# Start-up of the front phase: column and row transposes, the first modulation block and the first four activation turns rescheduled across PE, ACT and DVE

A Trainium2 kernel in raw Bass, reviewed for correctness before it was run.

## The reference

~~~python
import jax, jax.numpy as jnp
from jax import lax
import numpy as np
D_MODEL = 1024
BATCH = 1
SEQ = 256
DEPTH = 1
DEC_BATCH = 1
DEC_SEQ = 2048
PAST_LEN = 256
GRID_W = 64
N_HEADS_A = 8
HEAD_DIM = 64
W_A = N_HEADS_A * HEAD_DIM
W_B = 512
CONV_K = 31
CONV_PAD = CONV_K // 2
WIN_R_MAX = 8
WIN_C = 16
EPS = 1e-6
PROJ_SPLITS = (W_A, 2 * W_A, 3 * W_A, 4 * W_A, 4 * W_A + 2 * W_B, 4 * W_A + 3 * W_B)
D_IN = 4 * W_A + 3 * W_B + 2 * D_MODEL
kernel_name = "gated_natten_conformer_prefix_diffusion"
def rmsnorm(x, g):
    xf = x.astype(jnp.float32)
    y = xf * lax.rsqrt(jnp.mean(xf * xf, axis=-1, keepdims=True) + EPS)
    return (y * g.astype(jnp.float32)).astype(x.dtype)
def layernorm(x, g, b):
    xf = x.astype(jnp.float32)
    mu = jnp.mean(xf, axis=-1, keepdims=True)
    var = jnp.mean(jnp.square(xf - mu), axis=-1, keepdims=True)
    y = (xf - mu) * lax.rsqrt(var + EPS)
    return (y * g.astype(jnp.float32) + b.astype(jnp.float32)).astype(x.dtype)
def context_attention(q, k, v):
    s = jnp.einsum('bqhd,bkhd->bhqk', q, k).astype(jnp.float32) * (HEAD_DIM ** -0.5)
    p = jax.nn.softmax(s, axis=-1).astype(v.dtype)
    o = jnp.einsum('bhqk,bkhd->bqhd', p, v)
    return o.reshape(q.shape[0], q.shape[1], W_A)
def neighbourhood_attention(q, k, v, ck, cv, table):
    B, L, H, Dh = q.shape
    rows = L // GRID_W
    wr = min(WIN_R_MAX, rows)
    r = jnp.arange(rows)
    r0 = jnp.clip(r - wr // 2, 0, rows - wr)
    band = r0[:, None] + jnp.arange(wr)[None, :]
    cq = jnp.arange(GRID_W)
    c0 = jnp.clip(cq - WIN_C // 2, 0, GRID_W - WIN_C)
    col_ok = (cq[None, :] >= c0[:, None]) & (cq[None, :] < c0[:, None] + WIN_C)
    dr = band - r[:, None] + (WIN_R_MAX - 1)
    dc = jnp.clip(cq[None, :] - cq[:, None] + (WIN_C - 1), 0, 2 * WIN_C - 2)
    bias = table[:, dr[:, None, :, None], dc[None, :, None, :]]
    qg = q.reshape(B, rows, GRID_W, H, Dh)
    kb = k.reshape(B, rows, GRID_W, H, Dh)[:, band]
    vb = v.reshape(B, rows, GRID_W, H, Dh)[:, band]
    scale = Dh ** -0.5
    s_win = jnp.einsum('brchd,brkwhd->bhrckw', qg, kb).astype(jnp.float32) * scale
    s_win = s_win + bias.astype(jnp.float32)[None]
    s_win = jnp.where(col_ok[:, None, :], s_win, -jnp.inf)
    s_win = s_win.reshape(B, H, rows, GRID_W, wr * GRID_W)
    s_ctx = jnp.einsum('brchd,bshd->bhrcs', qg, ck).astype(jnp.float32) * scale
    p = jax.nn.softmax(jnp.concatenate([s_win, s_ctx], axis=-1), axis=-1).astype(v.dtype)
    p_win = p[..., :wr * GRID_W].reshape(B, H, rows, GRID_W, wr, GRID_W)
    p_ctx = p[..., wr * GRID_W:]
    o = jnp.einsum('bhrckw,brkwhd->brchd', p_win, vb) + jnp.einsum('bhrcs,bshd->brchd', p_ctx, cv)
    return o.reshape(B, L, H * Dh)
def conv_branch(glu, dw_w, dw_b, ln_g, ln_b):
    a, b = jnp.split(glu, 2, axis=-1)
    u = a * jax.nn.sigmoid(b)
    u = lax.conv_general_dilated(u, dw_w[:, None, :], window_strides=(1,),
                                 padding=[(CONV_PAD, CONV_PAD)],
                                 dimension_numbers=('NWC', 'WIO', 'NWC'),
                                 feature_group_count=W_B) + dw_b
    return jax.nn.silu(layernorm(u, ln_g, ln_b))
def mixer_layer(x, mod, rms_g, w_in, b_in, dw_w, dw_b, ln_g, ln_b, w_proj_a, w_proj_b, w_out, attend):
    shift, scale, gate = jnp.split(mod, 3, axis=-1)
    h = rmsnorm(x, rms_g) * (1 + scale) + shift
    q, k, v, z_a, glu, z_b, gates = jnp.split(h @ w_in + b_in, PROJ_SPLITS, axis=-1)
    B, L, _ = x.shape
    q = q.reshape(B, L, N_HEADS_A, HEAD_DIM)
    k = k.reshape(B, L, N_HEADS_A, HEAD_DIM)
    v = v.reshape(B, L, N_HEADS_A, HEAD_DIM)
    y_a = attend(q, k, v) * jax.nn.silu(z_a)
    y_b = conv_branch(glu, dw_w, dw_b, ln_g, ln_b) * jax.nn.silu(z_b)
    g_a, g_b = jnp.split(jax.nn.sigmoid(gates), 2, axis=-1)
    m = g_a * (y_a @ w_proj_a) + g_b * (y_b @ w_proj_b)
    return x + gate * (m @ w_out), k, v
def setup_inputs(seed: int = 0) -> dict:
    key = jax.random.key(seed)
    ks = jax.random.split(key, 20)
    n = jax.random.normal
    f32 = jnp.float32
    return {
        "x_prompt": n(ks[0], (BATCH, SEQ, D_MODEL), f32),
        "x_sample": n(ks[1], (DEC_BATCH, DEC_SEQ, D_MODEL), f32),
        "cache_k": n(ks[2], (DEC_BATCH, DEPTH, PAST_LEN, N_HEADS_A, HEAD_DIM), f32),
        "cache_v": n(ks[3], (DEC_BATCH, DEPTH, PAST_LEN, N_HEADS_A, HEAD_DIM), f32),
        "c": n(ks[4], (DEC_BATCH, D_MODEL), f32),
        "c_ctx": n(ks[5], (D_MODEL,), f32),
        "rms_g": 1.0 + 0.1 * n(ks[6], (DEPTH, D_MODEL), f32),
        "w_ada": 0.5 * D_MODEL ** -0.5 * n(ks[7], (DEPTH, D_MODEL, 3 * D_MODEL), f32),
        "b_ada": 0.01 * n(ks[8], (DEPTH, 3 * D_MODEL), f32),
        "w_in": D_MODEL ** -0.5 * n(ks[9], (DEPTH, D_MODEL, D_IN), f32),
        "b_in": 0.01 * n(ks[10], (DEPTH, D_IN), f32),
        "rel_bias": 0.1 * n(ks[11], (DEPTH, N_HEADS_A, 2 * WIN_R_MAX - 1, 2 * WIN_C - 1), f32),
        "dw_w": CONV_K ** -0.5 * n(ks[12], (DEPTH, CONV_K, W_B), f32),
        "dw_b": 0.01 * n(ks[13], (DEPTH, W_B), f32),
        "ln_g": 1.0 + 0.1 * n(ks[14], (DEPTH, W_B), f32),
        "ln_b": 0.01 * n(ks[15], (DEPTH, W_B), f32),
        "w_proj_a": W_A ** -0.5 * n(ks[16], (DEPTH, W_A, D_MODEL), f32),
        "w_proj_b": W_B ** -0.5 * n(ks[17], (DEPTH, W_B, D_MODEL), f32),
        "w_out": D_MODEL ** -0.5 * n(ks[18], (DEPTH, D_MODEL, D_MODEL), f32),
        "final_g": 1.0 + 0.1 * n(ks[19], (D_MODEL,), f32),
    }
def reference(x_prompt, x_sample, cache_k, cache_v, c, c_ctx, rms_g, w_ada, b_ada, w_in, b_in,
              rel_bias, dw_w, dw_b, ln_g, ln_b, w_proj_a, w_proj_b, w_out, final_g):
    x = x_prompt
    ks, vs = [], []
    for l in range(DEPTH):
        mod_ctx = jax.nn.silu(c_ctx) @ w_ada[l] + b_ada[l]
        x, k, v = mixer_layer(x, mod_ctx, rms_g[l], w_in[l], b_in[l], dw_w[l], dw_b[l], ln_g[l], ln_b[l],
                              w_proj_a[l], w_proj_b[l], w_out[l], context_attention)
        ks.append(k)
        vs.append(v)
    y_prompt = rmsnorm(x, final_g)
    state_k = jnp.stack(ks, axis=1)
    state_v = jnp.stack(vs, axis=1)
    z = x_sample
    for l in range(DEPTH):
        mod_lat = (jax.nn.silu(c) @ w_ada[l] + b_ada[l])[:, None, :]
        attend = lambda q, k, v, l=l: neighbourhood_attention(q, k, v, cache_k[:, l], cache_v[:, l], rel_bias[l])
        z, _, _ = mixer_layer(z, mod_lat, rms_g[l], w_in[l], b_in[l], dw_w[l], dw_b[l], ln_g[l], ln_b[l],
                              w_proj_a[l], w_proj_b[l], w_out[l], attend)
    y_sample = rmsnorm(z, final_g)
    return (y_prompt, y_sample, state_k, state_v)
_drawn_inputs = setup_inputs
def setup_inputs(seed=0):
    import zlib
    import numpy as np
    out = dict(_drawn_inputs(seed))
    spreads = {}
    factors = {'cache_k': 8.0,
     'cache_v': 7.398,
     'b_ada': 4.474,
     'b_in': 6.309,
     'rel_bias': 64.0,
     'dw_b': 8.0,
     'ln_g': 7.644,
     'ln_b': 64.0}
    for name, (base, spread) in spreads.items():
        noise = np.random.default_rng([zlib.crc32(name.encode()), seed]).standard_normal(out[name].shape)
        drawn = base * np.exp(spread * noise) if base else spread * noise
        out[name] = __import__('jax').numpy.asarray(drawn.astype(out[name].dtype))
    for name, factor in factors.items():
        out[name] = (out[name] * factor).astype(out[name].dtype)
    return out
~~~

## The kernel before

This version passed the check below.

Parts that the change does not touch are left out, as marked.

~~~python
from contextlib import ExitStack
import numpy as np
import concourse.bass as bass
from concourse import mybir
F32 = mybir.dt.float32
F32R = mybir.dt.float32r
BF16 = mybir.dt.bfloat16
ALU = mybir.AluOpType
ACT = mybir.ActivationFunctionType
AX_X = mybir.AxisListType.X
ds = bass.ds
P = 128
D = 1024
KC = D // P
LAT, CTX = 2048, 256
TOK = LAT + CTX
HEADS, DH = 8, 64
WA = WB = 512
TAPS, PAD = 31, 15
GRID, ROWS = 64, 32
WIN_R, WIN_C = 8, 16
EPS = 1e-6
# ... lines 23 to 27 left out
D_IN = G0 + 2 * D
R_BIN, R_DWB, R_LNG, R_LNB, R_RMS, R_BADA, R_C = 0, 44, 48, 52, 56, 64, 88
R_END = R_C + 2 * KC
CHUNKS = [(0, 512), (512, 512), (1024, 512), (1536, 512), (LAT, CTX)]
H = KC // 2
STEPS = [(c, k) for c in (0, 1, 4, 2, 3) for k in range(KC)]
STEP_AT = {s: i for i, s in enumerate(STEPS)}
TURNED_BY = [11, 12, 13, 14, 15, 16, 16, 16, 16]
GROUP_A = GROUP_B = None
HT_W = 8
RMS = [(0, 0, 2), (0, 2, 2), (1, 0, 2), (1, 2, 2), (4, 0, 2), (2, 0, 2), (2, 2, 2), (3, 0, 2), (3, 2, 2)]
RMS_AT = {(c, first): j for j, (c, first, _) in enumerate(RMS)}
OP_AT = {"A11": 0, "A12": 1, "S2": 2, "S1": 3, "S3": 4, "S4": 5, "A22": 6}
W_AT = {"B11": 0, "B21": 1, "T2": 2, "T1": 3, "T3": 4, "T4": 5, "B22": 6}
FACTORS = {"P1": ("A11", "B11"), "P2": ("A12", "B21"), "P6": ("S2", "T2"), "Q5": ("S1", "T1"), "P7": ("S3", "T3"),
           "P4": ("A22", "T4"), "Q3": ("S4", "B22")}
W_GROUPS = [(0, 2), (2, 4), (4, 6), (6, 7)]
GROUP_OF = {"P1": 1, "P2": 1, "P6": 2, "Q5": 2, "P7": 3, "P4": 3, "Q3": 4}
PART = {"C11": (0, 0), "C12": (1, 0), "C21": (0, 1), "C22": (1, 1)}
# ... lines 47 to 58 left out
FIRST, SECOND = pair_list()
PAIRS = FIRST + SECOND
NQ1, NQ = len(FIRST), len(PAIRS)
LAST_A, LAST_B = NQ - 2, NQ - 1
GLU_AT = [q for q, (kind, _, _) in enumerate(PAIRS) if kind == "glu"]
UNITS = [(0, 0), (1, 0), (2, 0), (0, 1), (1, 1), (2, 1), (3, 1), (3, 0)]
U1W, U2W = 2 * PAD + 1024 - PAD, 2 * PAD + 1024 + PAD + CTX + PAD
C1W, C2W = U1W - 2 * PAD, U2W - 2 * PAD
U_CTX = 2 * PAD + 1024 + PAD
# ... lines 68 to 101 left out
BLOCKS, CUNITS = context_list()
NB = len(BLOCKS)
CU_AT = {u: i for i, u in enumerate(CUNITS)}
ORDER = product_order()
CU0 = len(UNITS) + 7 * NQ1
MM_AT = {p: len(UNITS) + i + 1 + (len(CUNITS) if p[1] >= NQ1 else 0) for i, p in enumerate(ORDER)}
BLOCK_UNIT = [CU_AT[kind, n] for n, (kind, _) in enumerate(BLOCKS)]
CU_BANK = [(0, 2, 1, 3)[i % 4] for i in range(len(CUNITS))]
SLOT_OF_BLOCK = [(0, 5, 6, 1, 2, 3, 4)[n % 7] for n in range(36)] + [5, 6, 1, 2, 0, 4, 3, 5]
SLOT_BEFORE = [max([m for m in range(n) if SLOT_OF_BLOCK[m] == s], default=None) for n, s in enumerate(SLOT_OF_BLOCK)]
LOAD_AFTER = {n: [m for m in range(NB) if SLOT_BEFORE[m] == n] for n in range(NB)}
LAST_USE = {s: max(n for n in range(NB) if SLOT_OF_BLOCK[n] == s) for s in range(7)}
HALF_SLOTS = [0, 1, 6, 7, 4, 5, 2, 3, 8, 9]
# ... lines 115 to 145 left out
ACT_AT, SUM_AT = ({u: i + 1 for i, u in enumerate(seq)} for seq in copy_order())
def low_on_pool(q):
    return q >= 2 and q != NQ1 and PAIRS[q][0] != "q"
LOW_AT, DVE_LOWS, POOL_LOWS = {}, [0], [0]
# ... lines 150 to 208 left out
ROLES = {"q": ("hi", "lo"), "k": ("full", "hi", "lo"), "sk": ("out",), "ck": ("hi", "lo"), "v": ("full",), "sv": ("out",),
# ... lines 210 to 235 left out
def modulation(nc, io, cst, hT_hi, hT_lo):
    pl = front_plan()
    cx = context_plan([pl.at_context[s] for s in (5, 6, 7)])
    io.gate = nc.dram_tensor("gate_rows_dram", (2, D), F32, kind="Internal").ap()
    io.q_rows = nc.dram_tensor("q_rows", (HEADS, 2, DH, TOK), F32, kind="Internal").ap()
    io.k_hi, io.k_lo = (nc.dram_tensor(f"k_{h}_rows", (WA, KW), F32, kind="Internal").ap() for h in ("hi", "lo"))
    io.z_rows = nc.dram_tensor("z_rows", (HEADS, 2, DH, TOK // 2), F32, kind="Internal").ap()
    io.u_ctx = nc.dram_tensor("glu_context", (WB, CTX), F32, kind="Internal").ap()
    io.mem = mem = nc.sbuf_base - 2 * KC * HT_W * 4 - 4 * D
    io.stack = ctx = ExitStack()
    sem = lambda n: ctx.enter_context(nc.semaphore(n))
    def put(name, shape, at, dtype=F32):
        return nc.alloc_sbuf_tensor_at(name, shape, dtype, offset=mem + at)
    OP, HB = 16384, 8192
    WB_AT = [7 * OP, 7 * OP + 28672]
    RAW_AT = WB_AT[1] + 28672
    OUT_AT = RAW_AT + 8192
    HI_AT = OUT_AT + 5 * 2048
    ACC_AT = HI_AT + 3 * 2048
    U_AT = ACC_AT + 5248
    SQ_AT = U_AT + 5376
    SMALL_AT = SQ_AT + 2048
# ... lines 258 to 294 left out
    scale1, bias1 = put("scale1", [P, KC, 2], OUT_AT + 1024), put("scale_bias1", [P, KC], OUT_AT + 1024 + 64)
    taps = put("tap_rows", [P, P], OUT_AT + 1536)
    ada_row = put("ada_row", [P, 2, 512], OUT_AT + 2048)
    silu_wide, fold = put("silu_wide", [P, KC, 32], OUT_AT + 6144), put("fold_rows", [P, 2], OUT_AT + 7168)
    table_pad = put("table_pad", [HEADS, BT], U_AT)
    wada = [put(f"w_ada{i}", [P, 2, KC, 256], OP * o) for i, o in enumerate((4, 5, 6, 4))]
    wgate = put("w_gate", [P, KC, 256], HI_AT)
    gacc, grow = put("gate_acc", [P, 2, 256], HI_AT + 8192), put("gate_row", [1, 2, 256], HI_AT + 10240)
    gbias = put("gate_bias", [1, D], HI_AT + 12288)
    io.banks = banks = ctx.enter_context(nc.psum_tensor("banks", [P, 8, 512], F32))
    Z = banks[:, 4]
    ps_acc = banks[:, 5:8].rearrange("p a n -> p (a n)")
    ps_rows, ps_taps, ps_c = banks[:, 5, 0:R_C], banks[:, 6, 0:4 * TAPS], banks[:, 7, 0:2 * KC]
    ps_sum = [banks[:, 3], banks[:, 4]]
    ps_ada = [a.rearrange("p (h m g) -> p h m g", m=2, g=2) for a in (banks[:, 3, 0:8], banks[:, 4, 0:8])]
    ps_gate = banks[:, 7]
    start_in, rows_in = sem("start_in"), sem("rows_in")
    x_sem = {(c, f): sem(f"x_in{c}_{f}") for c, f in ((0, 0), (0, 2), (1, 0), (1, 2), (4, 0))}
    dve_set, tab_move = sem("constants_set"), sem("bias_table_moved")
    ada_in, gate_in, gb_in = [sem(f"weights_in{i}") for i in range(8)], sem("gate_in"), sem("gate_bias_in")
    cols_done, ada_out, ada_mm, ada_sum = sem("columns_done"), sem("rows_out"), sem("ada_turned"), sem("ada_sum")
    sq_done, rms_done, xn_done = sem("sq_done"), sem("rms_done"), sem("xn_done")
    tr_done, hf_done, hi_done, lo_done = sem("tr_done"), sem("hf_done"), sem("h_hi_done"), sem("h_lo_done")
    s_sum, s_hid, s_lod = sem("s_sums"), sem("s_hi_done"), sem("s_lo_done")
    w_in, w_t, w_hid, w_lod, w_low = sem("w_in"), sem("w_sums"), sem("w_hi_done"), sem("w_lo_done"), sem("w_lo_pool")
# ... lines 320 to 328 left out
    F_W, F_ONE, F_TR = 4, len(UNITS), 3
# ... lines 330 to 349 left out
    def slot_ap(q, part):
        return stg[:, c_slot(q, part)]
    def x_tile(c, t):
        if c == 0:
            return x_first[:, t]
# ... lines 355 to 360 left out
        return hf[(2 if c % 2 == 0 else 4) + k // H][:, k % H]
    def h_pair(c, k):
        if c == 4:
            return hc_hi[:, k], hc_lo[:, k]
        if c % 2 == 0:
            return a_hi[k // H][:, k % H], a_lo[k // H][:, k % H]
        if k >= H:
            return a_hi[6][:, k - H], a_lo[6][:, k - H]
        return a21_hi[:, k], a21_lo[:, k]
    def turn_place(s):
        c, k = STEPS[s]
        if c < 2:
            return banks[:, 5 + s % 3]
        if c == 4:
            return banks[:, 7, CTX * (k % 2):CTX * (k % 2) + CTX]
        return banks[:, 4 + 3 * (s % 2)]
    def turn_before(s):
        if s < 16:
            return s - 3 if s >= 3 else None
        if s < 24:
            return s - 1 if s >= 18 and s % 2 == 0 else None
        return s - 2 if s >= 26 else None
    def wait_c_free(eng, q, part):
        if q == LAST_B and part in ("C21", "C22"):
            wait_hi_read(eng, pl.last_hi[c_slot(q, part)])
            return
        back = 2 if part == "C12" else 1
        s = c_slot(q, part)
        if q < back:
            eng.wait_ge(out_d[s], pl.unit_total[s])
            return
# ... lines 392 to 485 left out
    def load_block(sp, n):
# ... lines 487 to 491 left out
        elif s == 3:
            sp.wait_ge(tr_done, F_TR + 24)
        elif s < 5:
            sp.wait_ge(mm, MM_AT[{1: "Q5", 2: "P7", 4: "Q3"}[s], NQ1 - 1])
# ... lines 496 to 508 left out
    def store_part(sp, q, part):
# ... lines 510 to 517 left out
        if kind == "z" or kind == "g":
# ... lines 519 to 522 left out
            if kind == "z" and col < ZA0 + WA:
                head = (col - ZA0) // DH
                for i in range(2):
                    sp.dma_start(io.z_rows[head + i, c % 2, :, 512 * (c // 2):512 * (c // 2) + 512],
                                 stg[DH * i:DH * i + DH, s]).then_inc(out_d[s], 16)
            else:
                sp.dma_start(io.proj[col:col + P, tok], stg[:, s]).then_inc(out_d[s], 16)
# ... lines 530 to 536 left out
        for i, (done, count, slot) in enumerate(((outs, pl.out_at[q, part], h), (lk, pl.hk_at[q, part], s))):
            sp.wait_ge(done, count)
            if kind == "q":
                head = (col - Q0) // DH
                for j in range(2):
                    sp.dma_start(io.q_rows[head + j, i, :, tok], stg_r[DH * j:DH * j + DH, slot].bitcast(F32)).then_inc(out_d[slot], 16)
            else:
                dst = (io.k_hi, io.k_lo)[i]
# ... lines 545 to 556 left out
    def load_u_ctx(sp, j):
        b = j - 4
        if b:
            sp.wait_ge(tap_done, TAPS * j)
        else:
            sp.wait_ge(u_pad, 2)
# ... lines 563 to 566 left out
    def store_unit(sp, i):
# ... lines 568 to 573 left out
        if kind in ("q", "k", "ck"):
            for j, r in enumerate(("hi", "lo")):
                h = half[r]
                if kind == "q":
                    head = (col - Q0) // DH
                    for e in range(2):
                        sp.dma_start(io.q_rows[head + e, j, :, LAT:TOK], xo_r[DH * e:DH * e + DH, h].bitcast(F32)).then_inc(xo_d[h], 16)
                else:
                    at = LAT if kind == "k" else TOK
# ... lines 583 to 586 left out
        if kind == "sk":
            sp.dma_start(io.state_k[:, col - K0:col - K0 + P].rearrange("(t p) d -> p t d", p=P), tiles).then_inc(xo_d[h], 16)
        elif kind == "sv":
            for dst in (io.v[LAT:TOK, col - V0:col - V0 + P], io.state_v[:, col - V0:col - V0 + P]):
                sp.dma_start(dst.rearrange("(t p) d -> p t d", p=P), tiles).then_inc(xo_d[h], 16)
        elif kind == "val":
            sp.dma_start(io.u_ctx[col - GA0:col - GA0 + P], xo[:, h]).then_inc(xo_d[h], 16)
# ... lines 594 to 601 left out
    def front_sync(sp, load_first):
        def load_ada(i):
            if i == 3:
                sp.wait_ge(ada_sum, 1)
            for h in range(2):
                col = h * D + 256 * i
# ... lines 608 to 618 left out
                sp.wait_ge(mm, len(UNITS))
                sp.wait_ge(tab_move, 16 + 16 * QC)
                sp.dma_start(gbias[:], io.b_ada[2 * D:3 * D].unsqueeze(0)).then_inc(gb_in, 16)
            col = 2 * D + 256 * g
            sp.dma_start(wgate[:], io.w_ada[:, col:col + 256].rearrange("(c p) n -> p c n", p=P)).then_inc(gate_in, 16)
        def store_gate(g):
            sp.wait_ge(grow_done, g + 1)
            sp.dma_start(io.gate[:, 256 * g:256 * g + 256].unsqueeze(0), grow[:]).then_inc(grow_out, 16)
        for r, a in ((0, io.c_ctx), (KC, io.c)):
            sp.dma_start(c_rows[r:r + KC, :], a.rearrange("(r p) -> r p", p=P)).then_inc(start_in, 16)
        sp.dma_start(cst.ident[:], io.ident).then_inc(start_in, 16)
        load_x(sp, 0, 0)
        load_x(sp, 0, 2)
        load_ada(0)
        load_first_w(0)
        load_ada(1)
        load_first_w(1)
        load_ada(2)
        load_first_w(2)
        load_ada(3)
        load_x(sp, 1, 0)
        load_x(sp, 1, 2)
        sp.wait_ge(dve_set, 2)
        pad3 = table_pad[:].rearrange("h (r c) -> h r c", c=BW_C)
        sp.dma_start(pad3[:, 4:19, 8:39], io.rel_bias).then_inc(tab_move, 16)
        load_first_w(3)
# ... lines 645 to 763 left out
    def front_pool(pool):
        pool.memset(half[:], -0.5).then_inc(rms_done, 1)
        pool.wait_ge(rms_done, 1)
        def inverse_root(j):
            c, first, w = RMS[j]
            t = slice(4 * c + first, 4 * c + first + w)
            pool.wait_ge(sq_done, 2 * j + 2)
            if j:
                pool.wait_ge(rms_done, 2 * j + 1)
            pool.tensor_scalar(tmp[:, 0:w], ssum[:, t], 1.0 / D, EPS, ALU.mult, ALU.add).then_inc(rms_done, 1)
            pool.wait_ge(rms_done, 2 * j + 2)
            pool.tensor_tensor(rstd[:, t], tmp[:, 0:w], half[:, 0:w], ALU.pow).then_inc(rms_done, 1)
        def key_low(q, part):
            if (q, part) not in pl.hk_at:
# ... lines 778 to 848 left out
    S_AT = {s: n + 1 for n, s in enumerate(("S1", "S2", "S3", "S4"))}
    def front_act(act, first_exponents):
# ... lines 851 to 853 left out
        act.dma_start(taps[0:4 * TAPS, :], io.dw_w.rearrange("k (b p) -> (k b) p", p=P)).then_inc(rows_in, 16)
        act.wait_ge(tr_done, 1)
        act.activation(silu_c[:], ps_c, ACT.Silu).then_inc(ada_out, 1)
        act.wait_ge(dve_set, 1)
        act.activation(silu_wide[:, :, 0:2], ps_c.rearrange("p (g k) -> p k g", g=2), ACT.Silu).then_inc(ada_out, 1)
        sq = [0]
        def row_of(i):
            act.wait_ge(ada_sum, i + 1)
            if i >= 2:
                act.wait_ge(ada_mm, i - 1)
            act.activation(ada_row[:, i % 2], ps_sum[i % 2], ACT.Copy).then_inc(ada_out, 1)
        def squares(c, t):
            if t % 2 == 0:
                act.wait_ge(*x_in[c, t])
            if sq[0]:
                act.wait_ge(sq_done, sq[0])
            act.activation(square[:], x_tile(c, t), ACT.Square, accum_out=ssum[:, 4 * c + t:4 * c + t + 1]).then_inc(sq_done, 1)
            sq[0] += 1
        def first_high(n):
            act.wait_ge(bw_in[n % 2], 16 * (n // 2 + 1))
            act.activation(fw_hi[n][:], fw_raw[n % 2][:], ACT.Copy).then_inc(bw_hid, 1)
        def modulate(s):
            c, k = STEPS[s]
            w, g = CHUNKS[c][1], 0 if c == 4 else 1
            if s < KC and s % 2 == 0:
                act.wait_ge(cols_done, 4 + 3 * (s // 2) + 3)
            act.wait_ge(tr_done, F_TR + s + (2 if c == 4 and s % 2 == 0 else 1))
            act.activation(h_f32(c, k), turn_place(s)[:, 0:w], ACT.Identity,
                           bias=cst.shift[:, k, g:g + 1], scale=cst.scale[:, k, g:g + 1]).then_inc(hf_done, 1)
        def evict_unit(u):
            n, c = UNITS[u]
# ... lines 885 to 888 left out
        def high(q, group):
# ... lines 890 to 896 left out
            if q == 0:
                act.wait_ge(tr_done, F_TR + KC)
            elif q == 1:
                act.wait_ge(mm, 6)
# ... lines 901 to 910 left out
            else:
                src = t_raw[b][:, a:e]
            act.activation(w_hi[b][:, a:e], src, ACT.Copy, scale=scale).then_inc(w_hid, 1)
        def s_high(g, i, half_of=None):
            op = (2, 3, 4, 5)[i]
# ... lines 916 to 918 left out
            part = slice(0, H) if half_of is None else slice(2 * half_of, 2 * half_of + 2)
            act.activation(a_hi[op][:, part], s_raw[op][:, part], ACT.Copy).then_inc(s_hid, 2 if half_of is None else 1)
        def first_part(q):
            kind, cols = cols_of(q)
# ... lines 923 to 925 left out
        def second_part(q):
            kind, cols = cols_of(q)
            wait_c_free(act, q, "C12")
            act.wait_ge(mm, MM_AT["P6", q])
            act.activation(part_ap(q, "C12"), result_ap(q, banks[:, q % 2]), ACT.Identity, bias=bias_of(kind, cols[1]), scale=-1.0).then_inc(copied, 1)
        def third_part(q):
            kind, cols = cols_of(q)
            wait_c_free(act, q, "C22")
            act.wait_ge(mm, MM_AT["P7", q])
            act.activation(part_ap(q, "C22"), result_ap(q, banks[:, q % 2]), ACT.Identity, bias=bias_of(kind, cols[1]), scale=-1.0).then_inc(copied, 1)
        def fourth_part(q):
            kind, cols = cols_of(q)
# ... lines 938 to 942 left out
        def key_high(q, part):
            wait_hi_free(act, q, part)
            wait_summed(act, q, part)
            act.activation(stg_r[:, pl.hi_slot[q, part]], slot_ap(q, part), ACT.Copy).then_inc(outs, 1)
        def finish_part(q, part):
            kind, cols = cols_of(q)
# ... lines 949 to 960 left out
        def value_copy(q, part):
# ... lines 962 to 964 left out
            act.wait_ge(vt, pl.vt_at[q, part])
            act.activation(stg[:, pl.hi_slot[q, part]], Z, ACT.Copy).then_inc(outs, 1)
        def conv_copy(j):
            w = C1W if j < 4 else C2W
            act.wait_ge(tap_done, TAPS * (j + 1))
            if j:
                act.wait_ge(conv_d, conv_out(j))
            else:
                act.wait_ge(gmm_done, 4)
            act.activation(acc_sb[:, 0:w], ps_acc[:, 0:w], ACT.Copy).then_inc(conv_c, 1)
        def block_high(n):
            s = SLOT_OF_BLOCK[n]
            act.wait_ge(bw_in[s], 16 * cw_count[n] + (32 if s < 2 else 0))
            act.activation(cw_hi[s][:], cw_raw[s][:], ACT.Copy, scale=scale_of(BLOCKS[n][0])).then_inc(bw_hid, 1)
        def evict_context(i):
            kind, n = CUNITS[i]
# ... lines 981 to 988 left out
                act.activation(xo[:, cx.half[i, "full"]], src, ACT.Identity, bias=bias_of(kind, col)).then_inc(one_out, 1)
            wait_half_free(act, i, role)
            dst = (xo_r if role == "hi" else xo)[:, cx.half[i, role]]
            if kind in ("sk", "ck", "sv"):
                op = act.activation(dst, src, ACT.Copy)
            else:
                op = act.activation(dst, src, func_of(kind), bias=bias_of(kind, col))
            op.then_inc(one_out, 1)
        squares(0, 0)
        squares(0, 1)
        squares(0, 2)
        squares(0, 3)
        row_of(0)
        first_high(0)
        modulate(0)
        modulate(1)
        row_of(1)
        first_high(1)
        modulate(2)
        modulate(3)
        first_high(2)
        row_of(2)
        modulate(4)
        modulate(5)
        row_of(3)
        squares(1, 0)
        squares(1, 1)
# ... lines 1016 to 1134 left out
        finish_part(b, "C22")
        finish_part(a, "C12")
        first_exponents()
        finish_part(b, "C12")
        fourth_part(a)
        fourth_part(b)
    def front_dve(dve, first_softens):
        dve.memset(silu_wide[:], 0.0).then_inc(dve_set, 1)
        dve.memset(table_pad[:], 0.0).then_inc(dve_set, 1)
        dve.memset(ones[:], 1.0).then_inc(dve_set, 1)
        dve.wait_ge(start_in, 48)
        dve.tensor_reduce(fold[:], cst.ident[:].rearrange("p (g c) -> p c g", g=4)[:, 0:2], AX_X, ALU.add).then_inc(dve_set, 1)
        dve.wait_ge(tr_done, 2)
        dve.tensor_copy(cst.cols[:, 0:R_C], ps_rows).then_inc(cols_done, 1)
        dve.wait_ge(tr_done, 3)
        dve.tensor_copy(cst.taps[:], ps_taps).then_inc(cols_done, 1)
        dve.wait_ge(cols_done, 2)
        dve.tensor_scalar(cst.qbias[:], cst.cols[:, 0:4], -DH ** -0.5, None, ALU.mult).then_inc(cols_done, 1)
        dve.tensor_scalar(bias1[:], cst.cols[:, R_BADA + KC:R_BADA + 2 * KC], 1.0, None, ALU.add).then_inc(cols_done, 1)
        def normalize(j, tiles=(0, 1)):
            c, first, n = RMS[j]
            dve.wait_ge(rms_done, 2 * j + 3)
            for t in tiles:
                x = x_tile(c, first + t)
                dve.tensor_scalar(x, x, rstd[:, 4 * c + first + t:4 * c + first + t + 1], None, ALU.mult).then_inc(xn_done, 1)
        def first_low(n):
            dve.wait_ge(bw_hid, n + 1)
            dve.tensor_tensor(fw_lo[n][:], fw_raw[n % 2][:], fw_hi[n][:].bitcast(F32), ALU.subtract).then_inc(bw_lod, 1)
        def coefficients(i):
            dve.wait_ge(ada_mm, i + 1)
            if i == 0:
                dve.wait_ge(cols_done, 4)
            k = slice(2 * i, 2 * i + 2)
            wide = lambda a: a.unsqueeze(2).to_broadcast([P, 2, 2])
            dve.tensor_tensor(scale1[:, k], ps_ada[i % 2][:, 1], wide(bias1[:, k]), ALU.add
                              ).then_inc(cols_done, 1)
            dve.tensor_tensor(cst.shift[:, k], ps_ada[i % 2][:, 0],
                              wide(cst.cols[:, R_BADA + 2 * i:R_BADA + 2 * i + 2]), ALU.add).then_inc(cols_done, 1)
            dve.wait_ge(cols_done, 4 + 3 * i + 1)
            dve.tensor_tensor(cst.scale[:, k], scale1[:, k], wide(cst.cols[:, R_RMS + 2 * i:R_RMS + 2 * i + 2]),
                              ALU.mult).then_inc(cols_done, 1)
        def split_high(s):
            c, k = STEPS[s]
# ... lines 1178 to 1187 left out
        def low(q, group):
# ... lines 1189 to 1191 left out
            if group in (0, 3):
                if q == 0:
                    dve.wait_ge(bw_lod, 4)
                    dve.wait_ge(tr_done, F_TR + KC)
                elif q >= 2 and q not in (NQ1, NQ1 + 1):
                    dve.wait_ge(mm, MM_AT[("P2", "", "", "Q3")[group], q - 2])
# ... lines 1198 to 1208 left out
        def operand_sum(g, name, part_of=None):
            part = slice(0, H) if part_of is None else slice(2 * part_of, 2 * part_of + 2)
            if name == "S1":
                dve.wait_ge(hf_done, 16 if g == 0 else 38 + 2 * part_of)
                dve.wait_ge(tr_done, F_TR + (16 if g == 0 else 40 if part_of else 38))
                op = dve.tensor_tensor(s_raw[3][:, part], hf[4][:, part], hf[5][:, part], ALU.subtract)
            elif name == "S2":
# ... lines 1216 to 1233 left out
        def sum_11(q):
            dve.wait_ge(mm, MM_AT["P2", q])
            dve.wait_ge(copied, ACT_AT["s1", q])
            dve.tensor_tensor(part_ap(q, "C11"), result_ap(q, Z), part_ap(q, "C11"), ALU.add).then_inc(summed, 1)
        def sum_12(q):
            dve.wait_ge(mm, MM_AT["Q3", q])
            dve.wait_ge(copied, ACT_AT["s2", q])
            dve.tensor_tensor(part_ap(q, "C12"), result_ap(q, banks[:, 2 + q % 2]), part_ap(q, "C12"), ALU.add).then_inc(summed, 1)
        def sum_22(q):
            dve.wait_ge(mm, MM_AT["Q5", q])
            dve.wait_ge(copied, ACT_AT["s3", q])
            dve.tensor_tensor(part_ap(q, "C22"), result_ap(q, banks[:, 2 + q % 2]), part_ap(q, "C22"), ALU.add).then_inc(summed, 1)
        def glu_second(q):
            j = GLU_AT.index(q)
# ... lines 1248 to 1251 left out
            if j:
                dve.wait_ge(tap_done, TAPS * j)
            dve.tensor_tensor(u_buf[:, at:at + 512], slot_ap(q, "C22"), slot_ap(q, "C21"), ALU.mult).then_inc(u_done, 1)
            b = j % 4
            if j < 4:
# ... lines 1257 to 1260 left out
        def glu_first(q):
# ... lines 1262 to 1264 left out
            dve.wait_ge(outs, pl.out_at[q, "C11"])
            dve.tensor_tensor(u_buf[:, at:at + 512], slot_ap(q, "C12"), glu_gate[:], ALU.mult).then_inc(u_done, 1)
        def tap(j, k):
            w, b = C1W if j < 4 else C2W, j % 4
# ... lines 1269 to 1277 left out
            else:
                dve.wait_ge(tap_done, TAPS * j + k)
                op = dve.scalar_tensor_tensor(dst, src, by, dst, ALU.mult, ALU.add)
            op.then_inc(tap_done, 1)
# ... lines 1282 to 1297 left out
        def gate_bias(g):
# ... lines 1299 to 1302 left out
            dve.tensor_tensor(grow[:], ps_gate[0:1].rearrange("p (e n) -> p e n", e=2),
                              gbias[:, 256 * g:256 * g + 256].unsqueeze(1).to_broadcast([1, 2, 256]), ALU.add).then_inc(grow_done, 1)
        def block_low(n):
            s, scale = SLOT_OF_BLOCK[n], scale_of(BLOCKS[n][0])
# ... lines 1307 to 1309 left out
        def evict_context(i):
# ... lines 1311 to 1315 left out
            if kind == "val":
# ... lines 1317 to 1319 left out
                dve.scalar_tensor_tensor(xo[:, cx.half[i, "out"]], src, bias_of(kind, col),
                                         xo[:, cx.half[CU_AT["gate", n - 1], "sig"]], ALU.add, ALU.mult).then_inc(one_dve, 1)
                return
            wait_half_free(dve, i, "lo")
            dve.wait_ge(one_out, cx.on_act[i])
            hi, lo = xo_r[:, cx.half[i, "hi"]].bitcast(F32), xo_r[:, cx.half[i, "lo"]]
            if kind == "ck":
                op = dve.tensor_tensor(lo, src, hi, ALU.subtract)
            else:
                op = dve.scalar_tensor_tensor(lo, src, bias_of(kind, col), hi, ALU.add, ALU.subtract)
            op.then_inc(one_dve, 1)
        normalize(0)
        normalize(1)
        coefficients(0)
        first_low(0)
        split(0)
        split(1)
        first_low(1)
        coefficients(1)
        split(2)
        split(3)
        first_low(2)
        coefficients(2)
        split(4)
        split(5)
        coefficients(3)
        split(6)
        normalize(2)
        split(7)
        normalize(3)
        first_low(3)
# ... lines 1351 to 1462 left out
    def front_pe(pe, first_scores):
        pe.wait_ge(start_in, 48)
        pe.transpose(ps_c, c_rows[:], cst.ident[0:2 * KC, 0:2 * KC]).then_inc(tr_done, 1)
        pe.wait_ge(ada_out, 2)
        pe.wait_ge(dve_set, 4)
        def ada_products(i):
            pe.wait_ge(ada_in[i], 32)
            if i >= 2:
                pe.wait_ge(cols_done, 4 + 3 * (i - 1))
            for r in range(KC // 4):
                for g in range(4):
                    last = pe.matmul(ps_sum[i % 2][32 * g:32 * g + 32], silu_wide[:, 4 * r + g], wada[i][:, :, 4 * r + g],
                                     start=(r == 0), stop=(r == KC // 4 - 1))
            last.then_inc(ada_sum, 1)
        def turn_row(i):
            pe.wait_ge(ada_out, 2 + i + 1)
            for h in range(2):
                for m in range(2):
                    at = 256 * h + P * m
                    last = pe.matmul(ps_ada[i % 2][:, h, m], ada_row[:, i % 2, at:at + P], fold[:], start=True, stop=True)
            last.then_inc(ada_mm, 1)
        tiles_before = {0: 4, 1: 8, 4: 10, 2: 14, 3: 18}
        def turn(s):
            c, k = STEPS[s]
            if k == 0:
                pe.wait_ge(xn_done, tiles_before[c])
            if turn_before(s) is not None:
                pe.wait_ge(hf_done, turn_before(s) + 1)
            elif s == 16:
                pe.wait_ge(grow_done, 4)
                pe.wait_ge(hf_done, 16)
            elif s == 24:
                pe.wait_ge(summed, SUM_AT["c11", NQ1 - 1])
                pe.wait_ge(hf_done, 24)
            for t in range(CHUNKS[c][1] // P):
                tr = pe.transpose(turn_place(s)[:, P * t:P * t + P], x_tile(c, t)[:, P * k:P * k + P], cst.ident[:])
            tr.then_inc(tr_done, 1)
        def unit_products(u, k):
            n, c = UNITS[u]
# ... lines 1502 to 1504 left out
            pe.matmul(out, fw_hi[n][:, k], lo, start=False, stop=False)
            op = pe.matmul(out, fw_lo[n][:, k], hi, start=False, stop=(k == KC - 1))
            if k == KC - 1:
                op.then_inc(mm, 1)
        def step(i, which):
            pe.wait_ge(lo_done, i + 1)
            for u in which:
                if i < KC:
                    pe.wait_ge(bw_lod, UNITS[u][0] + 1)
                elif i == KC and u >= 4:
                    pe.wait_ge(one_out, u - 3)
                unit_products(u, i % KC)
        pe.wait_ge(rows_in, 16 * 7)
        pe.transpose(ps_rows, rows[0:R_C, :], cst.ident[0:R_C, 0:R_C]).then_inc(tr_done, 1)
        pe.transpose(ps_taps, taps[0:4 * TAPS, :], cst.ident[0:4 * TAPS, 0:4 * TAPS]).then_inc(tr_done, 1)
        pe.wait_ge(cols_done, 2)
        for s in range(3):
            turn(s)
        ada_products(0)
        turn_row(0)
        ada_products(1)
        step(0, [0])
        step(1, [0])
        turn_row(1)
        turn(3)
        turn(4)
        step(0, [1])
        step(1, [1])
        step(2, [0, 1])
        turn(5)
        step(3, [0, 1])
        turn(6)
        ada_products(2)
        step(0, [2])
        step(1, [2])
        turn_row(2)
        step(2, [2])
        step(3, [2])
        ada_products(3)
        turn(7)
        step(4, [0, 1, 2])
        turn_row(3)
# ... lines 1547 to 1620 left out
        def turn_values(q, part):
# ... lines 1622 to 1631 left out
            for t in range(4):
                tr = pe.transpose(Z[:, P * t:P * t + P], stg[:, c_slot(q, part), P * t:P * t + P], cst.ident[:])
            tr.then_inc(vt, 1)
        def gate_matmul(g):
            pe.wait_ge(gchain, 16 * g + 16)
# ... lines 1637 to 1752 left out
QR, QC = 8, 16
BANDS = [(0, 12, 0), (4, 16, 1), (12, 16, 1), (20, 12, 2)]
SETS = [(0, 24, 0), (8, 32, 1), (24, 32, 1), (40, 24, 2)]
ROW_TYPES = [(4, 12), (0, 16), (0, 12)]
COL_TYPES = [(8, 24), (0, 32), (0, 24)]
BW_R, BW_C = 16, 47
BT = 24 * BW_C
ST = (QR - 1) * BW_C + BW_R * BW_C
MASKED = 1e30
LT = 16
TPH = LT + CTX // P
NG = 3
NT = HEADS * TPH
KW = TOK + CTX
# ... lines 1767 to 1771 left out
T_W = _o
# ... lines 1773 to 1786 left out
def attend(nc, io, cst):
    ctx = io.stack
    sem = lambda n: ctx.enter_context(nc.semaphore(n))
# ... lines 1790 to 1836 left out
    PAIRS = [(8 * e + b, 8 * e + 4 + b) for e in range(2) for b in range(4)] + [(LT, LT + 1)]
    PPH = len(PAIRS)
    TILES = [i for pair in PAIRS for i in pair]
    BODY = [(m // TPH, TILES[m % TPH]) for m in range(NT)]
# ... lines 1841 to 1861 left out
    TURN_BANK, TURNED_BEFORE, LN_AFTER = {}, {}, {}
# ... lines 1863 to 1878 left out
    Y_PARTS = [([0], 4), ([1], 8), ([2], 9)]
# ... lines 1880 to 2233 left out
MC = [(0, 256), (256, 512), (768, 512), (1280, 512), (1792, 512)]
NTOK = TOK // P
TILE_CHUNK = [0, 0] + [c for c in range(1, 5) for _ in range(4)]
RING = [4, 5, 0, 1, 2, 3]
OUT_BANKS = [6, 7, 4, 5, 0, 1, 2, 3]
OUT_TILES = list(range(14, NTOK)) + list(range(14))
PLAIN = 4
OUT_UNITS = [(0, 0), (0, 1), (1, 0), (1, 1), (2, 0), (2, 1), (3, 1), (3, 0)]
NU, NE = len(OUT_UNITS), (NTOK - PLAIN) // 2
BLOCK_PRODUCTS = [("P1", "A11", "B11"), ("P5", "S1", "T1"), ("P6", "S2", "T2"), ("P2", "A12", "B21"), ("P7", "S3", "T3"),
                  ("P3", "S4", "B22"), ("P4", "A22", "T4")]
OM_AT = {(n, e): NU + 7 * e + i + 1 for e in range(NE) for i, (n, _, _) in enumerate(BLOCK_PRODUCTS)}
PARTS = {"C11": (0, 0, "P2"), "C22": (1, 1, "P7"), "C12": (0, 1, "P3"), "C21": (1, 0, "P4")}
Z_AT = {(part, e): NU + 4 * e + i + 1 for e in range(NE) for i, part in enumerate(PARTS)}
SLOT_TILE = {"A11": 0, "S1": 0, "S2": 1, "A12": 1, "S3": 2, "S4": 2, "A22": 3}
SUMS = {"S1": ("A21", "A22"), "S2": ("S1", "A11"), "S3": ("A11", "A21"), "S4": ("A12", "S2")}
T_SUMS = {"T1": ("B12", "B11"), "T3": ("B22", "B12"), "T2": ("B22", "T1"), "T4": ("B21", "T2")}
T_HIGHS, T_LOWS = ["T1", "T3", "T2", "T4"], ["T1", "T3", "T2", "T4"]
POOL_SUMS = [("T2", 0), ("T4", 0)] + [(s, e) for e in range(NE) for s in ("S1", "S2", "S3", "S4")]
POOL_SUM_AT = {s: i + 1 for i, s in enumerate(POOL_SUMS)}
HIGHS = ["A11", "S1", "S2", "A12", "S3", "S4", "A22"]
LOWS = ["A11", "S1", "A12", "S2", "S3", "S4", "A22"]
HIGH_AT = {(s, e): 7 * e + i + 1 for e in range(NE) for i, s in enumerate(HIGHS)}
LOW_OF = {(s, e): 7 * e + i + 1 for e in range(NE) for i, s in enumerate(LOWS)}
M_UNITS = [(0, o, b) for e in ((0, 1, 2), (3, 4), (5, 6), (7,)) for b in range(2) for o in e]
M_UNITS += [(c, o, b) for c in range(1, 5) for o in range(8) for b in range(2)]
M_AT = {u: n for n, u in enumerate(M_UNITS)}
XR = 5
MR = 4
LN_AT = [TPH * 2 + 10, TPH * 2 + 16] + [TPH * n + 15 for n in range(3, 7)]
EARLY = 6
BLOCK_SEM = {"B11": 0, "B12": 1, "B22": 2, "B21": 3}
class Tail:
    pass
def tail(nc, io, cst):
    T = Tail()
    ctx = io.stack
    sem = lambda n: ctx.enter_context(nc.semaphore(n))
# ... lines 2272 to 2282 left out
    Y_AT = ln_at + 18432
    X_AT = Y_AT + 32768
# ... lines 2285 to 2726 left out
    WP_AT = [4, 6, 7, 9, 10, 12, 15]
    WO_AT = [1, 2, 3, 4, 6, 8, 10, 12]
    YA_AT = [(8, 10), (8, 11)]
# ... lines 2730 to 3109 left out
IN_NAMES = ["x_prompt", "x_sample", "cache_k", "cache_v", "c", "c_ctx", "rms_g", "w_ada", "b_ada", "w_in", "b_in",
            "rel_bias", "dw_w", "dw_b", "ln_g", "ln_b", "w_proj_a", "w_proj_b", "w_out", "final_g"]
OUTS = [("y_prompt", (CTX, D)), ("y_sample", (LAT, D)), ("state_k", (CTX, WA)), ("state_v", (CTX, WA))]
class Arrays:
    pass
def build(nc, io):
    io.proj = nc.dram_tensor("proj", (D_IN, TOK), F32, kind="Internal").ap()
    io.v = nc.dram_tensor("v_tokens", (TOK, WA), F32, kind="Internal").ap()
    io.conv = nc.dram_tensor("conv", (WB, TOK), F32, kind="Internal").ap()
    io.ya = nc.dram_tensor("ya", (WA, TOK), F32, kind="Internal").ap()
    io.m = nc.dram_tensor("merged", (D, TOK), F32, kind="Internal").ap()
    io.table = nc.dram_tensor("shifted_bias", (HEADS, QC, ST), F32, kind="Internal").ap()
    cst = Arrays()
    with ExitStack() as ctx:
        sb = lambda n, s, d=F32: ctx.enter_context(nc.sbuf_tensor(n, s, d))
# ... lines 3125 to 3130 left out
        with ExitStack() as c2:
            hT_hi = c2.enter_context(nc.sbuf_tensor("hT_hi", [P, KC, HT_W], F32R))
            hT_lo = c2.enter_context(nc.sbuf_tensor("hT_lo", [P, KC, HT_W], F32R))
            modulation(nc, io, cst, hT_hi, hT_lo)
            with nc.sbuf_tensor("xn_b", [P, 8, D], F32) as xn:
# ... lines 3136 to 3140 left out
def kernel(**inputs):
# ... lines 3142 to 3154 left out
    for name, a in given.items():
        a = np.ascontiguousarray(a).reshape(flat.get(name, np.shape(a)))
        arrays[f"in_{name}"] = a
        aps[name] = nc.dram_tensor(f"in_{name}", a.shape, mybir.dt.from_np(a.dtype), kind="ExternalInput").ap()
    for name, shape in OUTS:
        aps[name] = nc.dram_tensor(f"out_{name}", shape, F32, kind="ExternalOutput").ap()
# ... lines 3161 to 3167 left out
~~~

## The change

The change shortens the kernel's start by letting PE transpose the first two token tiles of chunk 0 as soon as they are normalised, before the parameter rows and the first modulation weights arrive. Parameter rows and taps move to banks 0 and 1, and a fourth early turn takes bank 2, so four turns can be half filled at once. ACT normalises tile 3 while DVE normalises tile 2, and DVE instead of ACT copies the first modulation row out of PSUM. The first modulation weights are also loaded ahead of the second pair of token tiles.

~~~diff
--- before.py
+++ after.py
@@ -303,9 +303,9 @@
     gbias = put("gate_bias", [1, D], HI_AT + 12288)
     io.banks = banks = ctx.enter_context(nc.psum_tensor("banks", [P, 8, 512], F32))
     Z = banks[:, 4]
     ps_acc = banks[:, 5:8].rearrange("p a n -> p (a n)")
-    ps_rows, ps_taps, ps_c = banks[:, 5, 0:R_C], banks[:, 6, 0:4 * TAPS], banks[:, 7, 0:2 * KC]
+    ps_rows, ps_taps, ps_c = banks[:, 0, 0:R_C], banks[:, 1, 0:4 * TAPS], banks[:, 7, 0:2 * KC]
     ps_sum = [banks[:, 3], banks[:, 4]]
     ps_ada = [a.rearrange("p (h m g) -> p h m g", m=2, g=2) for a in (banks[:, 3, 0:8], banks[:, 4, 0:8])]
     ps_gate = banks[:, 7]
     start_in, rows_in = sem("start_in"), sem("rows_in")
@@ -369,15 +369,15 @@
         return a21_hi[:, k], a21_lo[:, k]
     def turn_place(s):
         c, k = STEPS[s]
         if c < 2:
-            return banks[:, 5 + s % 3]
+            return banks[:, 2 if s == 3 else 5 + (s if s < 3 else s - 4) % 3]
         if c == 4:
             return banks[:, 7, CTX * (k % 2):CTX * (k % 2) + CTX]
         return banks[:, 4 + 3 * (s % 2)]
     def turn_before(s):
         if s < 16:
-            return s - 3 if s >= 3 else None
+            return None if s < 4 else s - 3 if s >= 7 else s - 4
         if s < 24:
             return s - 1 if s >= 18 and s % 2 == 0 else None
         return s - 2 if s >= 26 else None
     def wait_c_free(eng, q, part):
@@ -627,10 +627,10 @@
         for r, a in ((0, io.c_ctx), (KC, io.c)):
             sp.dma_start(c_rows[r:r + KC, :], a.rearrange("(r p) -> r p", p=P)).then_inc(start_in, 16)
         sp.dma_start(cst.ident[:], io.ident).then_inc(start_in, 16)
         load_x(sp, 0, 0)
+        load_ada(0)
         load_x(sp, 0, 2)
-        load_ada(0)
         load_first_w(0)
         load_ada(1)
         load_first_w(1)
         load_ada(2)
@@ -997,10 +997,11 @@
         squares(0, 0)
         squares(0, 1)
         squares(0, 2)
         squares(0, 3)
-        row_of(0)
         first_high(0)
+        act.wait_ge(rms_done, 5)
+        act.activation(x_first[:, 3], x_first[:, 3], ACT.Copy, scale=rstd[:, 3:4]).then_inc(xn_done, 1)
         modulate(0)
         modulate(1)
         row_of(1)
         first_high(1)
@@ -1143,15 +1144,19 @@
         dve.memset(table_pad[:], 0.0).then_inc(dve_set, 1)
         dve.memset(ones[:], 1.0).then_inc(dve_set, 1)
         dve.wait_ge(start_in, 48)
         dve.tensor_reduce(fold[:], cst.ident[:].rearrange("p (g c) -> p c g", g=4)[:, 0:2], AX_X, ALU.add).then_inc(dve_set, 1)
-        dve.wait_ge(tr_done, 2)
-        dve.tensor_copy(cst.cols[:, 0:R_C], ps_rows).then_inc(cols_done, 1)
-        dve.wait_ge(tr_done, 3)
-        dve.tensor_copy(cst.taps[:], ps_taps).then_inc(cols_done, 1)
-        dve.wait_ge(cols_done, 2)
-        dve.tensor_scalar(cst.qbias[:], cst.cols[:, 0:4], -DH ** -0.5, None, ALU.mult).then_inc(cols_done, 1)
-        dve.tensor_scalar(bias1[:], cst.cols[:, R_BADA + KC:R_BADA + 2 * KC], 1.0, None, ALU.add).then_inc(cols_done, 1)
+        def columns():
+            dve.wait_ge(tr_done, 2)
+            dve.tensor_copy(cst.cols[:, 0:R_C], ps_rows).then_inc(cols_done, 1)
+            dve.wait_ge(tr_done, 3)
+            dve.tensor_copy(cst.taps[:], ps_taps).then_inc(cols_done, 1)
+            dve.wait_ge(cols_done, 2)
+            dve.tensor_scalar(cst.qbias[:], cst.cols[:, 0:4], -DH ** -0.5, None, ALU.mult).then_inc(cols_done, 1)
+            dve.tensor_scalar(bias1[:], cst.cols[:, R_BADA + KC:R_BADA + 2 * KC], 1.0, None, ALU.add).then_inc(cols_done, 1)
+        def first_row():
+            dve.wait_ge(ada_sum, 1)
+            dve.tensor_copy(ada_row[:, 0], ps_sum[0]).then_inc(ada_out, 1)
         def normalize(j, tiles=(0, 1)):
             c, first, n = RMS[j]
             dve.wait_ge(rms_done, 2 * j + 3)
             for t in tiles:
@@ -1328,15 +1333,17 @@
             else:
                 op = dve.scalar_tensor_tensor(lo, src, bias_of(kind, col), hi, ALU.add, ALU.subtract)
             op.then_inc(one_dve, 1)
         normalize(0)
-        normalize(1)
+        columns()
+        first_row()
         coefficients(0)
+        normalize(1, (0,))
         first_low(0)
         split(0)
         split(1)
+        coefficients(1)
         first_low(1)
-        coefficients(1)
         split(2)
         split(3)
         first_low(2)
         coefficients(2)
@@ -1480,9 +1487,14 @@
                 for m in range(2):
                     at = 256 * h + P * m
                     last = pe.matmul(ps_ada[i % 2][:, h, m], ada_row[:, i % 2, at:at + P], fold[:], start=True, stop=True)
             last.then_inc(ada_mm, 1)
-        tiles_before = {0: 4, 1: 8, 4: 10, 2: 14, 3: 18}
+        tiles_before = {1: 8, 4: 10, 2: 14, 3: 18}
+        def first_turn(s, tiles):
+            pe.wait_ge(xn_done, tiles[-1] + 1)
+            for t in tiles:
+                tr = pe.transpose(turn_place(s)[:, P * t:P * t + P], x_tile(0, t)[:, P * s:P * s + P], cst.ident[:])
+            return tr
         def turn(s):
             c, k = STEPS[s]
             if k == 0:
                 pe.wait_ge(xn_done, tiles_before[c])
@@ -1513,26 +1525,27 @@
                     pe.wait_ge(bw_lod, UNITS[u][0] + 1)
                 elif i == KC and u >= 4:
                     pe.wait_ge(one_out, u - 3)
                 unit_products(u, i % KC)
+        for s in range(4):
+            first_turn(s, (0, 1))
         pe.wait_ge(rows_in, 16 * 7)
         pe.transpose(ps_rows, rows[0:R_C, :], cst.ident[0:R_C, 0:R_C]).then_inc(tr_done, 1)
         pe.transpose(ps_taps, taps[0:4 * TAPS, :], cst.ident[0:4 * TAPS, 0:4 * TAPS]).then_inc(tr_done, 1)
-        pe.wait_ge(cols_done, 2)
-        for s in range(3):
-            turn(s)
         ada_products(0)
         turn_row(0)
+        for s in range(4):
+            first_turn(s, (2, 3)).then_inc(tr_done, 1)
+        turn(4)
+        pe.wait_ge(cols_done, 2)
+        step(0, [0])
         ada_products(1)
-        step(0, [0])
         step(1, [0])
         turn_row(1)
-        turn(3)
-        turn(4)
+        turn(5)
         step(0, [1])
         step(1, [1])
         step(2, [0, 1])
-        turn(5)
         step(3, [0, 1])
         turn(6)
         ada_products(2)
         step(0, [2])
~~~

## The check

The check is the build for the chip, then a run in the instruction-level simulator with its race detector on. The run must end, and the outputs must be finite and agree with the reference within bounds. The ways it can end:

A. it passes
B. a data race: two accesses to the same memory (SBUF, PSUM or DRAM) that nothing orders, a PSUM bank conflict among them
C. a semaphore race: a wait that different increments can meet, or an increment or clear that is not ordered with a wait and can change what the wait sees
D. deadlock or hang: instructions wait on each other for ever, whether the build finds the cycle, the simulator stops, or the run times out
E. NaN or inf turns up in an output or on the way
F. wrong values: finite, but they differ from the reference by more than the check allows
G. a read of memory that was never written or still holds another tile's data, or an access out of bounds
H. the build refuses the kernel: no space, an operand or instruction that the hardware rules do not allow, or a check of the builder such as low-precision accumulation
I. the chip stops the program with an error

## The review, before the run

**`xn_done`: the riskiest place.** It used to count DVE normalisations in program order here, and PE's first wait was for all four. Now two engines increment it:
- DVE: `normalize(0)` gives tiles 0 and 1, and `normalize(1, (0,))` gives tile 2.
- ACT: `act.activation(x_first[:, 3], ..., scale=rstd[:, 3:4]).then_inc(xn_done, 1)` gives tile 3.

PE now also waits at a partial count. `first_turn(s, (0, 1))` runs `pe.wait_ge(xn_done, tiles[-1] + 1)`, which is 2, and then reads `x_tile(0, 0)` and `x_tile(0, 1)`. The intended pair is the two DVE increments.

What holds ACT's increment back is `act.wait_ge(rms_done, 5)`. That comes from Pool's `inverse_root(1)`, which needs `sq_done` 4 and its own earlier steps, all fed by ACT's squares. `first_high(0)` adds only a weight DMA. Nothing in that chain waits for DVE's `normalize(0)` or for PE's wait.

So tile 0 plus tile 3 can also make 2, and PE would then read tile 1 while DVE rewrites it. By likely timing DVE wins: it starts at `rms_done` 3, while ACT still has two 1024-element squares to do. The values should therefore come out right in a run, but timing is not an order. A detector that asks which increments can meet a wait has cause to report it.

The wait for 4 is sound. The fifth increment, in `normalize(2)`, needs `rms_done` 7, hence `sq_done` 6, and ACT issues those squares after its tile 3 copy.

**`ada_out`, also two engines now.** ACT gives 1 and 2, and DVE's `first_row` gives 3. `first_row` waits for `ada_sum` 1, which PE raises after its wait for `ada_out` 2. ACT's next increment, in `row_of(1)`, waits for `ada_sum` 2, raised after PE passed `ada_out` 3 in `turn_row(0)`. It is ordered both ways. ACT's reuse of `ada_row[:, 0]` in `row_of(2)` waits for `ada_mm` 1.

**Banks 0 and 1.** PE writes `ps_rows` and `ps_taps`, and DVE reads them after `tr_done` 2 and 3. `pe.wait_ge(cols_done, 2)` now stands before `step(0, [0])`, the first unit product. Safe.

**Bank 2.** Turn 3 sits there until `modulate(3)` reads it. The unit output banks are not shown; early products must use 0 to 2, and unit 2 in bank 2 fits. `step(0, [2])` follows `step(3, [0, 1])`, whose `lo_done` 4 implies `hf_done` 4. Safe on that reading.

**Banks 5 to 7.** Turns 4, 5, 6 reuse the banks of 0, 1, 2 and wait for `hf_done` 1, 2, 3. Turn 7 uses bank 5 and waits for turn 4. From there the step is 3, and turn 15 ends in bank 7. Turn 16 waits for `hf_done` 16. The gate weights load only after `mm` reaches 8, which needs every split of the first 16 steps. `ps_c` in bank 7 is read before `ada_out` 2. Safe.

**Half-filled banks.** The two transpose passes write columns 0:256 and 256:512. The Trainium skill's PSUM page says a starting write clears written-bits, not data, so the first half survives.

**Counts.** `tr_done` is still 3 before the turns and then 4 to 7, matching `F_TR + s + 1`. `cols_done` is 4 after `columns()` and 7 after `coefficients(0)`, as `modulate(0)` expects.

**Deadlock.** PE's second pass needs tile 2, which DVE does after `coefficients(0)`, and that needs `ada_mm` 1, raised earlier on PE. `turn(4)` needs `modulate(0)`. `row_of(1)` needs `ada_products(1)`, which follows `step(0, [0])`, which needs `split(0)`. `coefficients(1)` before `first_low(1)` is satisfied by `turn_row(1)`. No cycle.

**Shapes and numerics.** `rstd[:, 3:4]` is tile 3's column, and scaling in fp32 on ACT is the same multiply. ACT's earlier read of the tile is finished through `sq_done`. `first_high(0)` no longer waits behind `row_of(0)`; its destination's placement is not shown, so a small doubt remains.

Least trust: the wait for `xn_done` 2 in `first_turn`.

A 0.22, B 0.08, C 0.61, D 0.03, E 0.01, F 0.02, G 0.01, H 0.02, I 0.00

Forecast: C

## The result

The version failed with a semaphore race.

~~~text
SemaphoreRace: Activation (I-17556) increments semaphore 125:xn_done from 2 to 3 and is not ordered after PE (I-1995)'s wait for it >= 2, which can be met by DVE (I-13239) (incremented it to 1), DVE (I-13240) (incremented it to 2) and also by DVE (I-13239) (incremented it to 1) and this update: on hardware the wait may pass after either.
~~~

## The repair

A later version passed the same check. Against the failing version:

~~~diff
--- before.py
+++ after.py
@@ -993,18 +993,19 @@
                 op = act.activation(dst, src, ACT.Copy)
             else:
                 op = act.activation(dst, src, func_of(kind), bias=bias_of(kind, col))
             op.then_inc(one_out, 1)
         squares(0, 0)
         squares(0, 1)
         squares(0, 2)
         squares(0, 3)
         first_high(0)
+        act.wait_ge(xn_done, 2)
         act.wait_ge(rms_done, 5)
         act.activation(x_first[:, 3], x_first[:, 3], ACT.Copy, scale=rstd[:, 3:4]).then_inc(xn_done, 1)
         modulate(0)
         modulate(1)
         row_of(1)
         first_high(1)
         modulate(2)
         modulate(3)
         first_high(2)
~~~

## Why

The fault lies in two changed places taken together: a wait at a partial count, and a second engine that increments the same semaphore.

PE's new early pass runs `pe.wait_ge(xn_done, tiles[-1] + 1)` with `tiles` equal to `(0, 1)`, so it waits for 2. It then transposes `x_tile(0, 0)` and `x_tile(0, 1)`. The increments it means are the two that DVE makes in `normalize(0)`, one per tile.

ACT now also increments `xn_done`, after it scales tile 3: `act.activation(x_first[:, 3], x_first[:, 3], ACT.Copy, scale=rstd[:, 3:4]).then_inc(xn_done, 1)`. The wait in front of it is `act.wait_ge(rms_done, 5)`. Pool's memset makes `rms_done` 1, `inverse_root(0)` makes it 2 and 3, and `inverse_root(1)` makes it 4 and 5. Those steps need `sq_done` 2 and 4, which come from ACT's own squares. DVE's `normalize(0)` waits for `rms_done` 3 but feeds nothing back into that chain. ACT may therefore increment before DVE has finished tile 1, or even tile 0.

Two sets of increments can then meet the wait for 2. One is DVE's first and second. The other is DVE's first and ACT's. The message names exactly these: "DVE (I-13239) (incremented it to 1), DVE (I-13240) (incremented it to 2)", or I-13239 "and this update". In the reported run ACT's increment took the count "from 2 to 3", so DVE had won. The report concerns the missing order, not a value that went wrong in that run.

In the version before, PE's first wait was for 4 through `tiles_before[0]`, and ACT had no part in normalising tile 3. A wait for all four tiles would have stayed unambiguous even with two incrementing engines. The new wait for 4, in the pass over tiles `(2, 3)`, still needs every increment.

The repair is one line, `act.wait_ge(xn_done, 2)`, before ACT's wait for `rms_done`. ACT has not yet incremented, so the count reaches 2 only through DVE's first two increments, which are in DVE's program order. Once ACT may increment, tiles 0 and 1 are done, and PE's wait for 2 can no longer be met by DVE's first increment and ACT's.

This is a cure, not a silencing. The line does not place ACT's increment after PE's wait. It removes the second way to meet that wait, and the repaired version passed. It closes no cycle, because `normalize(0)` waits for `rms_done` 3, the squares behind that value come earlier on ACT, and DVE's wait before it is for the first loads (`start_in` 48).

The repair holds no unrelated lines. In the failing change, the bank moves, the reordered `load_ada(0)`, `columns()` and `first_row()` play no part in this message.

The evidence does not settle which of the four `first_turn(s, (0, 1))` calls I-1995 belongs to. The evidence does not show whether the failing version's outputs would have been right. A separate semaphore for tile 3 could be another repair, if one were free, PE also waited for it and the later counts of `xn_done` were lowered by one; it was not run.

## On a chip

It could do harm: if ACT's increment landed before DVE's second, PE could transpose tile 1 before or while DVE rewrites it, and wrong finite values could follow without an error. This rests on the code and on the overview page of the Trainium skill, by which engines run in parallel and synchronise only through semaphores. How often that order would occur on hardware is not shown, and DVE's head start of two squares suggests that it is unlikely.

## The review in hindsight

The review was right. The deciding step was to ask what holds ACT's increment back and to follow `rms_done` 5 through Pool to ACT's own squares: "Nothing in that chain waits for DVE's `normalize(0)` or for PE's wait." From that came "tile 0 plus tile 3 can also make 2", which is the pair of increments that the tool reports.

It also kept likely timing apart from order. It said that DVE should win, and the message shows ACT's increment going from 2 to 3. It still forecast the race, because no line enforced that outcome.

The same test cleared `ada_out`, which also gained a second incrementing engine. There ACT makes the first two increments, and each printed increment after them waits on something that PE raises after its own wait for the earlier count. The repaired version passes with `ada_out` unchanged. No real flaw shows.

## What to carry to other kernels

When work that one engine did is split over two engines that increment the same semaphore, list for every wait below the final count all the sets of increments that could meet it. Where all the increments are equal, as the ones here are, a partial count names particular tiles only if every increment not meant for it is held back until that count is reached. The cure that passed here was to make the second engine wait for the partial count before its first increment; check that such a wait closes no cycle. A head start in time does not count as order.
